# A change to a kernel

A Trainium2 kernel in raw Bass. Each change is traced through the code before it is run; then its result is given, and at the end why.

## The inputs

From the reference program:

~~~python
D_MODEL = 1024
BATCH = 1
SEQ = 256
DEPTH = 2
DEC_BATCH = 8
DEC_SEQ = 1
PAST_LEN = 2048
PAGE_SIZE = 128
N_EVEN = (DEPTH + 1) // 2
N_ODD = DEPTH // 2
MIX_A = D_MODEL // 2
MIX_B = D_MODEL - MIX_A
HG_HEAD_DIM = 128
HG_HEADS = MIX_A // HG_HEAD_DIM
GDN_HEAD_DIM = 128
GDN_HEADS = MIX_B // GDN_HEAD_DIM
GDN_CONV = 4
POOL_WINDOWS = (2, 4, 8, 16)
POOL_GROUPS = len(POOL_WINDOWS)
POOL_GROUP_DIM = D_MODEL // POOL_GROUPS
POOL_BUF = max(POOL_WINDOWS) - 1
D_FF = ((8 * D_MODEL // 3 + 127) // 128) * 128
IN_EVEN = 4 * MIX_A + 4 * MIX_B + 2 * GDN_HEADS
HG_CHUNK = 32
GDN_CHUNK = 64
EPS = 1e-6
kernel_name = 'hybrid_hgrn2_gdn_pool_decoder_step'
~~~

The reference program's inputs, by name, type and shape:

~~~text
x_prompt: float32 [1, 256, 1024]
x_sample: float32 [8, 1, 1024]
state_hgrn: float32 [1, 8, 4, 128, 128]
state_gdn: float32 [1, 8, 4, 128, 128]
state_gdn_conv: float32 [1, 8, 3, 1536]
state_pool: float32 [1, 8, 15, 1024]
hgrn_lb: float32 [1, 512]
w_in_even: float32 [1, 1024, 4104]
hgrn_norm_w: float32 [1, 128]
gdn_conv_w: float32 [1, 4, 1536]
gdn_a_log: float32 [1, 4]
gdn_dt_bias: float32 [1, 4]
gdn_norm_w: float32 [1, 128]
w_out_even: float32 [1, 1024, 1024]
pool_w_in: float32 [1, 1024, 1024]
pool_w_group: float32 [1, 4, 256, 256]
pool_scale: float32 [1, 1024]
norm_ffn1: float32 [2, 1024]
ffn1_w_gate: float32 [2, 1024, 2816]
ffn1_w_up: float32 [2, 1024, 2816]
ffn1_w_down: float32 [2, 2816, 1024]
norm_mix: float32 [2, 1024]
norm_ffn2: float32 [2, 1024]
ffn2_w_gate: float32 [2, 1024, 2816]
ffn2_w_up: float32 [2, 1024, 2816]
ffn2_w_down: float32 [2, 2816, 1024]
final_norm: float32 [1024]
~~~

## The kernel

This version passes the check below. Parts that the changes do not touch are left out, as marked.

~~~python
from contextlib import ExitStack
import numpy as np
import concourse.bass as bass
from concourse import mybir
F32 = mybir.dt.float32
F32R = mybir.dt.float32r
BF16 = mybir.dt.bfloat16
U16 = mybir.dt.uint16
ALU = mybir.AluOpType
ACT = mybir.ActivationFunctionType
P = 128
EPS = 1e-6
# ... lines 13 to 19 left out
HEADS, DH = 4, 128
# ... lines 21 to 32 left out
READ = {1: 4, 2: 5, 4: 6, 5: 7}
# ... lines 34 to 47 left out
def build(nc, A, O_):
# ... lines 49 to 55 left out
    with ctx:
# ... lines 57 to 138 left out
        KV3 = sb("KV3", [P, 2, 3, 32])
        KM = sb("KM", [96, HEADS, P], F32R)
        VM = sb("VM", [96, NSAMP, P], F32R)
        fold = sb("fold", [P, 32])
        headm = sb("headm", [96, HEADS])
# ... lines 144 to 152 left out
        ps = ctx.enter_context(nc.psum_tensor("ps", [P, 8, 512], F32))
# ... lines 154 to 168 left out
        def st(name):
            if name not in stage_sem:
                stage_sem[name] = sem(name)
            return stage_sem[name]
        PROW = VN[:, 0:2, :].rearrange("p i n -> p (i n)")[:, 0:KD * 23]
        block = ctx.enter_context(nc.Block())
        rstd2 = rstd[:, :].unsqueeze(1).broadcast_to([P, 2, TOK])
# ... lines 176 to 208 left out
        def both(a, step, l, mixed=False):
# ... lines 210 to 272 left out
        def even_scalar(act, tick, link, norm, root):
# ... lines 274 to 277 left out
            def tap0(c0):
                act.wait_ge(p_ready, c0 // 2 + 2 if c0 == 8 else (2 if c0 == 4 else 4))
                for c in range(c0, c0 + 4):
                    w = C_CONV + (CONV - 1) * CT + c
                    ins = A.activation(conv_acc(c), PT[:, 16 + c, 0:PROMPT], ACT.Identity, scale=par[:, w:w + 1])
# ... lines 283 to 285 left out
            slots(2, 6)
            tap0(4)
            slots(6, 7)
            act.wait_ge(st("gate_rows"), 1)
            A.activation(GB[:, 6, :], GB[:, 7, :], ACT.Sigmoid).then_inc(st("gate_act"), 1)
            link(A.activation(GB[:, 1, :], GB[:, 0, :], ACT.Abs))
            link(A.activation(GB[:, 3, :], GB[:, 1, :], ACT.Exp, scale=-1.0))
            slots(7, 8)
            A.activation(ab8[:, 2:3], ab8[:, 1:2], ACT.Exp)
            A.activation(GB[:, 4, :], GB[:, 3, :], ACT.Ln, bias=1.0).then_inc(st("gate_act"), 1)
            slots(8, 10)
            tap0(0)
            slots(10, 14)
            tap0(8)
            act.wait_ge(st("conv"), 1)
            for g in range(2):
                for c in range(CH):
                    A.activation(C[:, 4 * g:4 * g + 4, c * P:(c + 1) * P], conv_sums(g, c), ACT.Silu)
            A.activation(C[:, 0:8, PROMPT:TOK], C[:, 0:8, PROMPT:TOK], ACT.Silu).then_inc(st("conv_silu"), 1)
            slots(14, 15)
            act.wait_ge(st("tok_T"), 1)
            A.copy(SMALL[:, 0:32], ps[:, 6, 0:32]).then_inc(st("gb_tok"), 1)
            act.wait_ge(st("conv_silu"), 1)
            A.activation(hn[:, :, :], C[:, 0:8, :], ACT.Square).then_inc(st("norm_sq"), 1)
            slots(15, 16)
            act.wait_ge(st("gb_rows_mm"), 1)
            A.activation(SMALL[:, 96:128], ps[:, 7, 0:32], ACT.Exp)
            A.copy(SMALL[:, 128:160], ps[:, 7, 32:64]).then_inc(st("bs"), 1)
            act.wait_ge(st("cum_mm"), 2)
            A.activation(QE[:, :, :], psA[:, 4:8, :], ACT.Exp)
            A.activation(SMALL[:, 64:68], psA[:, 0:4, P - 1], ACT.Exp)
            A.activation(SMALL[:, 68:72], psA[:, 4:8, 0], ACT.Exp).then_inc(st("ebl"), 1)
            slots(16, 18)
            act.wait_ge(st("ncum"), 1)
            A.activation(SMALL[:, 48:56], SMALL[:, 40:48], ACT.Exp, scale=-1.0).then_inc(st("ebt"), 1)
            act.wait_ge(st("dec_diff"), 1)
            A.activation(DEC[:, :, :], DEC[:, :, :], ACT.Exp).then_inc(st("dec_exp"), 1)
            act.wait_ge(st("norm_ss"), 1)
            A.activation(RN[:, 0:HALF], ps[:, 7, 0:HALF], ACT.Sqrt, bias=eps[:, 0:1]).then_inc(st("norm_root"), 1)
            slots(18, 22)
            act.wait_ge(st("conv"), 2)
            for c in range(CH):
                A.activation(C[:, 8:12, c * P:(c + 1) * P], conv_sums(2, c), ACT.Silu)
            A.activation(C[:, 8:12, PROMPT:TOK], C[:, 8:12, PROMPT:TOK], ACT.Silu).then_inc(st("conv_silu"), 1)
            def decay_state(j):
                act.wait_ge(st(f"samp_in{j if j < 6 else j - 6}"), 16 if j < 6 else 32)
                h = j % 4
                for b in range(NSAMP):
                    col = SMALL[:, 96 + 8 * h + b:97 + 8 * h + b] if j < 4 else GG[:, h, PROMPT + b:PROMPT + b + 1]
                    ins = A.activation(SV(j)[:, b, :], SV(j)[:, b, :], ACT.Identity, scale=col)
                ins.then_inc(st("samp_dec"), 1)
            act.wait_ge(st("bs"), 1)
            for j in range(4):
                decay_state(j)
                slots(22 + j, 23 + j)
            act.wait_ge(p_ready, 10)
            act.wait_ge(st("conv"), 2)
            act.wait_ge(st("crow"), 1)
            qa, fa = PT[:, 0:4, :], PT[:, 4:8, :]
            qpv = QP.rearrange("p (h t) -> p h t", h=4)
            ksv = KS.rearrange("p (h t) -> p h t", h=4)
            A.activation(GG[:, :, :], fa, ACT.Sigmoid).then_inc(st("hg_g"), 1)
            A.activation(ksv, fa[:, :, 0:PROMPT], ACT.Sigmoid, scale=-1.0)
            A.activation(SMALL[:, 192:224].rearrange("p (h b) -> p h b", h=4), fa[:, :, PROMPT:TOK],
                         ACT.Sigmoid, scale=-1.0)
            slots(26, 27)
            act.wait_ge(st("tiles_T"), 1)
            A.copy(VT[:, :, :], psB).then_inc(st("tiles_copied"), 1)
            slots(27, 28)
            A.activation(qpv, qa[:, :, 0:PROMPT], ACT.Silu)
            A.activation(SMALL[:, 224:256].rearrange("p (h b) -> p h b", h=4), qa[:, :, PROMPT:TOK],
                         ACT.Silu).then_inc(st("hg_in"), 1)
            slots(28, 30)
            act.wait_ge(st("samp_read"), 1)
            A.copy(READS, ps[:, 6, :]).then_inc(st("read_rows"), 1)
            slots(30, 31)
            act.wait_ge(st("tiles_T"), 3)
            act.wait_ge(st("hg_in"), 1)
            A.copy(HVT, psD).then_inc(st("tiles_copied"), 1)
            act.wait_ge(st("samp_vn"), 1)
# ... lines 366 to 371 stand in the diff
                act.wait_ge(st("samp_read"), y + 2)
                A.copy(HREADS[y], ps[:, 7, 0:128]).then_inc(st("read_rows"), 1)
            for l in range(1, LEVELS):
                act.wait_ge(st("inv_x"), l)
                if l == 1:
                    act.wait_ge(st("inv"), 1)
                A.copy(X, psX).then_inc(st("inv_xc"), 1)
                if l > 1:
                    act.wait_ge(st("inv_u"), l - 1)
                    for side, bank in ((0, psV), (1, psT)):
                        if l < LEVELS - 1:
                            ins = A.copy(tiles(UP, l, side), tiles(bank, l, side))
                        else:
                            ins = A.copy(U[:, 4 * side:4 * side + 4, :], bank)
                    ins.then_inc(st("inv"), 1)
                if l == 3:
                    act.wait_ge(p_ready, 16)
                    gates[0]()
                if l == 1:
                    act.wait_ge(st("kv3"), 1)
                    A.copy(KVH[:, 0, :], SMALL[:, 192:224])
                    A.copy(KVH[:, 1, :].rearrange("p (h b) -> p h b", h=4), PT[:, 8:12, PROMPT:TOK])\
                        .then_inc(st("kv_hi"), 1)
                if l == LEVELS - 1:
                    gates[1]()
                    read_rows(1)
                    act.wait_ge(st("gates"), 1)
                    A.activation(PT[:, 12:16, :], PT[:, 12:16, :], ACT.Identity, scale=par[:, C_HGN:C_HGN + 1])
                    A.activation(PT[:, 28:32, :], PT[:, 28:32, :], ACT.Identity, scale=par[:, C_GDN:C_GDN + 1])\
                        .then_inc(st("gates"), 1)
                if l in READ:
                    decay_state(READ[l])
                if l == 4:
                    read_rows(0)
            act.wait_ge(st("s1_mm"), 1)
            A.copy(S1[:, :, :], psA[:, 0:4, :]).then_inc(st("s1"), 1)
            act.wait_ge(st("tiles_T"), 5)
            A.copy(HKT, psC).then_inc(st("tiles_copied"), 1)
            act.wait_ge(st("hs_mm"), 1)
            A.copy(HS1, ps[:, 2, :]).then_inc(st("hs1"), 1)
            A.activation(RN2[0:1, 0:1], eps[0:1, 0:1], ACT.Sqrt)
            act.wait_ge(st("ho_mm"), 1)
            act.wait_ge(st("norm_ss"), 1)
            A.activation(hn[:, 0:4, 0:PROMPT], psC.rearrange("p (h c) t -> p h (c t)", h=4), ACT.Square)
            act.wait_ge(st("so"), 2)
            A.activation(hn[:, 0:4, PROMPT:TOK], O[:, 0:4, PROMPT:TOK], ACT.Square).then_inc(st("norm_sq"), 1)
            act.wait_ge(st("norm_ss"), 2)
            act.wait_ge(st("qk_n"), 2)
            A.activation(RN[:, 0:HALF], ps[:, 2, 0:HALF], ACT.Sqrt, bias=eps[:, 0:1], scale=1.0 / DH).then_inc(st("norm_root"), 1)
            samples_stored(act, (4, 5))
            def round_o(tiles):
                for k in tiles:
                    act.wait_ge(st("o_norm"), k + 1)
                    A.copy(x_hi[:, k, :], O[:, k, :]).then_inc(st("o_hi"), 1)
            round_o(range(2))
            act.wait_ge(st("o_mm"), 1)
            for c in range(CH):
                A.activation(hn[:, 4:8, c * P:(c + 1) * P], psA[:, 4 * c:4 * c + 4, :], ACT.Square)
            A.activation(hn[:, 4:8, PROMPT:TOK], O[:, 4:8, PROMPT:TOK], ACT.Square).then_inc(st("norm_sq"), 1)
            round_o(range(2, 4))
            act.wait_ge(st("norm_ss"), 3)
            A.activation(RN2[:, 0:HALF], ps[:, 6, 0:HALF], ACT.Sqrt, bias=eps[:, 0:1], scale=1.0 / DH).then_inc(st("norm_root"), 1)
            tick(S_WOUT)
            round_o(range(4, KD))
            for q in range(8):
                if q:
                    tick(S_WOUT + q)
                if q in (3, 4):
                    norm(2, range(2 * q - 6, 2 * q - 4))
            norm(2, range(4, 8))
        def odd_scalar(act, tick, norm, root):
            tick(S_PIN)
            root(4)
            for q in range(1, 4):
                tick(S_PIN + q)
            for q in range(4, 8):
                tick(S_PIN + q)
            norm(5, range(4))
            tick(S_FFN[3])
            norm(5, range(4, KD))
        @block.scalar
        def _(act):
# ... lines 454 to 470 left out
            def scaled(n, d):
                out = parts(n)[0][:, d, :] if n < 6 else XH[:, d * TOK:(d + 1) * TOK]
                nc.scalar.activation(out, x[:, d, :], ACT.Identity,
                                     scale=par[:, 8 * n + d:8 * n + d + 1]).then_inc(xwhi_done, 1)
# ... lines 475 to 540 left out
            nc.scalar.activation(seed[:, :], eps[:, 0:1], ACT.Identity)
# ... lines 542 to 585 left out
            for c in range(CH):
                act.wait_ge(st("y_T"), 2 * c + 1)
                nc.scalar.activation(PTf[:, c * D:c * D + 512], ps[:, 2 + 2 * c, :], ACT.Identity,
                                     scale=rinv[:, c:c + 1]).then_inc(st("y_ok0"), 1)
# ... lines 590 to 593 left out
        def even_vector(dve, tick, link, residual, weighted, root_inverse):
# ... lines 595 to 622 left out
            V.tensor_tensor(WAB[:, :, 0:8], WAB[:, :, 0:8], par[:, 8:16].unsqueeze(2).broadcast_to([P, KD, 8]), ALU.mult)\
# ... lines 624 to 658 left out
            def wall(j):
                return par[:, C_CONV + j * CT:C_CONV + (j + 1) * CT].unsqueeze(2).broadcast_to([P, CT, NSAMP])
# ... lines 661 to 673 left out
            for y in range(2):
                ins = V.tensor_tensor(SMALL[0:8, 256 + 32 * y:288 + 32 * y].rearrange("p (h b) -> p h b", h=4),
                                      GB[:, 5 + y, PROMPT:TOK].unsqueeze(1).broadcast_to([8, 4, NSAMP]),
                                      ident[0:8, 4 * y:4 * y + 4].unsqueeze(2).broadcast_to([8, 4, NSAMP]), ALU.mult)
# ... lines 678 to 684 left out
            slots(15, 16)
            evacuate(7)
            link(tap(8, 1))
            tap(8, 0).then_inc(st("conv"), 1)
            dve.wait_ge(st("gb_tok"), 1)
            tokv = SMALL[:, 0:32].rearrange("p (c y j) -> p c y j", c=2, y=2)
            beta = SMALL[:, 56:64]
            V.tensor_copy(beta.rearrange("p (c h) -> p c h", c=2), tokv[:, :, 1, 4:8])
            link(V.tensor_scalar(SMALL[:, 72:80].rearrange("p (c h) -> p c h", c=2), tokv[:, :, 1, 4:8], -1.0,
                                 None, ALU.mult))
            dve.wait_ge(st("cum_mm"), 1)
            V.tensor_scalar(SMALL[:, 40:48], ps[:, 6, 32:40], -1.0, None, ALU.mult).then_inc(st("ncum"), 1)
            dve.wait_ge(st("ncum"), 1)
            dve.wait_ge(st("ebl"), 1)
            dve.wait_ge(st("conv_silu"), 1)
            for i in range(8):
                ins = V.tensor_scalar(DEC[:, i, :], psA[:, i, :], SMALL[:, 40 + i:41 + i], 0.0, ALU.add, ALU.min)
            ins.then_inc(st("dec_diff"), 1)
            slots(16, 18)
            dve.wait_ge(st("norm_root"), 1)
            link(V.reciprocal(RN[:, 0:HALF], RN[:, 0:HALF]))
            V.tensor_scalar(RN[:, 0:HALF], RN[:, 0:HALF], qscale[:, 0:1], None, ALU.mult).then_inc(st("norm_r"), 1)
            slots(18, 19)
            for y, t0 in ((0, 4), (1, 0)):
                dve.wait_ge(st("norm_bc"), y + 1)
                V.tensor_tensor(C[:, t0:t0 + 4, :], C[:, t0:t0 + 4, :], ps[:, 4:8, 0:TOK], ALU.mult)\
                    .then_inc(st("qk_n"), 1)
                slots(19 + y, 20 + y)
            dve.wait_ge(st("dec_exp"), 1)
            V.tensor_copy(SMALL[:, 80:84], DEC[:, 0:4, P - 1])
            link(V.tensor_copy(SMALL[:, 84:88], DEC[:, 4:8, 0]))
            def by_chunk(a):
                return a[:, :, :].rearrange("p (c h) n -> p c h n", c=CH)
            def masks(a):
                return a[:, :, :].unsqueeze(2).broadcast_to([P, CH, 4, P])
            link(V.tensor_tensor(by_chunk(AT), by_chunk(DEC), masks(strict),
                                 ALU.mult))
            link(V.tensor_tensor(by_chunk(DEC), by_chunk(DEC), masks(causal),
                                 ALU.mult))
            slots(21, 24)
            dve.wait_ge(st("gram_mm"), 1)
            for i in range(8):
                ins = V.scalar_tensor_tensor(AT[:, i, :], psA[:, i, :], SMALL[:, 72 + i:73 + i], AT[:, i, :],
                                             ALU.mult, ALU.mult)
            link(ins)
            V.tensor_tensor(AT[:, 0:4, :], AT[:, 0:4, :], AT[:, 4:8, :], ALU.add).then_inc(st("gdn_in"), 1)
            slots(24, 25)
            dve.wait_ge(st("gram_mm"), 2)
            V.tensor_tensor(DEC[:, :, :], DEC[:, :, :], psB, ALU.mult).then_inc(st("gdn_in"), 1)
            slots(25, 26)
            dve.wait_ge(st("ebl"), 1)
            dve.wait_ge(st("qk_n"), 2)
            V.tensor_tensor(QE[:, :, :], QE[:, :, :], C[:, 0:4, P:2 * P], ALU.mult).then_inc(st("gdn_in"), 1)
            smp = slice(PROMPT, TOK)
            def hb(ap):
                return ap.rearrange("p (h b) -> p h b", h=4)
            vn, kq, tmp2 = WV[:, 0, :], WV[:, 1, :], WV[:, 2, :]
            V.tensor_tensor(hb(kq), C[:, 4:8, smp], C[:, 0:4, smp], ALU.mult).then_inc(st("samp_kq"), 1)
            dve.wait_ge(st("qk_zero"), 1)
            for bh in range(2):
                for y in range(2):
                    ins = V.tensor_copy(QK4[:, :, bh, :, 2 * bh + y],
                                        C[:, 4 * y:4 * y + 4, PROMPT + 4 * bh:PROMPT + 4 * bh + 4])
            ins.then_inc(st("qk4"), 1)
            rd = ps[:, 6, :].rearrange("p (h bl m) -> p h bl m", h=4, bl=4)[:, :, :, 0:4]\
                .rearrange("p h bl (bh y) -> p h bh bl y", bh=2)
            rdq = SMALL[:, 352:384]
            def hbb(ap):
                return ap.rearrange("p h (bh bl) -> p h bh bl", bh=2)
            def kv_parts(y, keys, values):
                dve.wait_ge(st("kv_hi"), y + 1)
                if y:
                    dve.wait_ge(st("kv_T"), 1)
                hi = KVH[:, :, :].bitcast(F32)
                k3, v3 = KV3[:, 0], KV3[:, 1]
                V.tensor_copy(k3[:, 0:2, :], hi[:, 0, :].unsqueeze(1).broadcast_to([P, 2, 32]))
                V.tensor_copy(v3[:, 0:3:2, :], hi[:, 1, :].unsqueeze(1).broadcast_to([P, 2, 32]))
                V.tensor_tensor(hb(k3[:, 2, :]), keys, hb(hi[:, 0, :]), ALU.subtract)
                V.tensor_tensor(hb(v3[:, 1, :]), values, hb(hi[:, 1, :]), ALU.subtract).then_inc(st("kv3"), 1)
            def kv_rows(y):
# ... lines 765 to 772 stand in the diff
            idb = ident[:, :].unsqueeze(1).broadcast_to([P, 8, P])
            def mask(m, n=4):
                return lvl[:, m, :].bitcast(U16).unsqueeze(1).broadcast_to([P, n, P])
            def halves(m, l, side, n=4):
                return half_cols(lvl[:, m, :].bitcast(U16), l, side).unsqueeze(1).broadcast_to([P, n, P >> (l + 1), 1 << l])
            def parts_of(bank, l):
                v = bank.rearrange("p h (c j r) -> p h c j r", c=CH, r=1 << l)
                return v[:, :, 0], v[:, :, 1]
            def merge(a, l, bank):
                c0, c1 = parts_of(bank, l)
                V.copy_predicated(tiles(a[:, 4:8, :], l, 0), halves(LEVELS + l, l, 0), c0)
                return V.copy_predicated(tiles(a[:, 0:4, :], l, 1), halves(l, l, 1), c1)
            def merge_att(l):
                return V.copy_predicated(tiles(ATT, l, 1),
                                         halves(l, l, 1, 8),
                                         tiles(psC, l, 1))
            dve.wait_ge(st("conv_rows_out"), 16)
            V.tensor_copy(T[:, :, :], idb)
            slots(26, 27)
            link(V.tensor_copy(UP, idb[:, 0:4, :]))
            slots(27, 28)
            dve.wait_ge(st("gdn_in"), 1)
            for side, m in ((0, LEVELS), (1, 0)):
                ins = V.copy_predicated(tiles(UP, 1, side), halves(m, 1, side), tiles(AT[:, 0:4, :], 1, side))
            ins.then_inc(st("inv"), 1)
            slots(28, 29)
            dve.wait_ge(st("tiles_T"), 2)
            V.copy_predicated(T[:, 4:8, :], mask(LEVELS), psX)
            V.copy_predicated(T[:, 0:4, :], mask(0), psX).then_inc(st("inv_tc"), 1)
            slots(29, 30)
            dve.wait_ge(st("hg_in"), 1)
            link(V.tensor_scalar(SMALL[:, 224:256], SMALL[:, 224:256], DH ** -0.5, None, ALU.mult))
            V.tensor_tensor(WV[:, 3, :], SMALL[:, 192:224], SMALL[:, 224:256], ALU.mult).then_inc(st("samp_kq"), 1)
            link(V.scalar_tensor_tensor(QG.rearrange("p (h t) -> p h t", h=4), QP.rearrange("p (h t) -> p h t", h=4),
                                        DH ** -0.5, GG[:, :, 0:PROMPT], ALU.mult, ALU.mult))
            V.tensor_scalar(QP, QP, DH ** -0.5, None, ALU.mult).then_inc(st("hg_q"), 1)
            dve.wait_ge(st("qk_zero"), 2)
            hq = SMALL[:, 224:256].rearrange("p (y z bh bl) -> p y z bh bl", y=2, z=2, bh=2)
            for z in range(2):
                for bh in range(2):
                    ins = V.tensor_copy(HQ4[:, :, z, bh, :, 2 * z + bh], hq[:, :, z, bh, :])
            ins.then_inc(st("qk4"), 1)
            rdh = SMALL[:, 256:288].rearrange("p (y z bh bl) -> p y z bh bl", y=2, z=2, bh=2)
            def read_columns(y):
                dve.wait_ge(st("read_T"), y + 2)
                V.tensor_copy(rdh[:, y].rearrange("p z bh bl -> p (z bh) bl"),
                              ps[:, 7, 256 + 128 * y:384 + 128 * y].rearrange("p (bl m) -> p m bl", bl=4)[:, 0:4, :])\
                    .then_inc(st("qk4"), 1)
            evacuate(14)
            V.memset(ATT[:, :, :], 0.0).then_inc(st("hg_merge"), 1)
            dve.wait_ge(st("read_T"), 1)
            V.tensor_copy(hbb(hb(rdq)), rd[:, :, :, :, 0])
            link(V.tensor_tensor(hbb(hb(tmp2)), hbb(C[:, 8:12, smp]), rd[:, :, :, :, 1], ALU.subtract))
            V.tensor_tensor(vn, tmp2, SMALL[:, 128:160], ALU.mult).then_inc(st("samp_vn"), 1)
            kv_parts(0, C[:, 4:8, smp], hb(vn))
            g = GG[:, :, 0:PROMPT]
            def level_update(l):
                half = 1 << l
                n = 1024 // (2 * half)
                if l == 0:
                    gv = g.rearrange("p h (j two) -> p h j two", two=2)
                    lb, rb = gv[:, :, :, 0], gv[:, :, :, 1]
                    q4 = QG.rearrange("p (h j two) -> p h j two", h=4, two=2)[:, :, :, 1]
                    k4 = KS.rearrange("p (h j two) -> p h j two", h=4, two=2)[:, :, :, 0]
                else:
                    tv = total(l - 1).rearrange("p (j two) -> p j two", two=2)
                    q4 = QG.rearrange("p (j two r) -> p j two r", two=2, r=half)[:, :, 1, :]
                    k4 = KS.rearrange("p (j two r) -> p j two r", two=2, r=half)[:, :, 0, :]
                    lb = tv[:, :, 0].unsqueeze(2).broadcast_to([P, n, half])
                    rb = tv[:, :, 1].unsqueeze(2).broadcast_to([P, n, half])
                V.tensor_tensor(k4, k4, rb, ALU.mult).then_inc(st("hg_k"), 1)
                V.tensor_tensor(q4, q4, lb, ALU.mult).then_inc(st("hg_lvl"), 1)
            def new_state(j):
                dve.wait_ge(st("samp_dec"), j + 1)
                dve.wait_ge(st("samp_outer"), j + 1)
                V.tensor_tensor(SV(j), SV(j), psD, ALU.add).then_inc(st("samp_new"), 1)
            kv_rows(0)
            evacuate(15)
            for r in range(LEVELS + 1):
                if 1 <= r < LEVELS:
# ... lines 853 to 860 left out
                if r == LEVELS:
                    dve.wait_ge(st("tiles_T"), 4)
                    read_columns(1)
                    V.tensor_tensor(KT[:, :, :], psA, SMALL[:, 80:88].unsqueeze(2).broadcast_to([P, 8, P]), ALU.mult)\
                        .then_inc(st("kt"), 1)
                    dve.wait_ge(st("vn_mm"), 1)
                    V.tensor_tensor(VN[:, 0:4, :], psB[:, 0:4, :], beta[:, 0:4].unsqueeze(2).broadcast_to([P, 4, P]),
# ... lines 868 to 895 left out
            totc = total(LEVELS - 1).rearrange("p (h c) -> p h c", h=4)[:, :, 1:2].broadcast_to([P, 4, P])
# ... lines 897 to 899 left out
            link(V.tensor_tensor(VN[:, 4:8, :], psA[:, 4:8, :],
                                 SMALL[:, 52:56].unsqueeze(2).broadcast_to([P, 4, P]), ALU.mult))
            V.tensor_tensor(VT[:, 4:8, :], VT[:, 4:8, :], VN[:, 4:8, :], ALU.subtract).then_inc(st("rhs1"), 1)
            dve.wait_ge(st("s1"), 1)
            V.tensor_tensor(S2[:, :, :], S1[:, :, :], SMALL[:, 68:72].unsqueeze(2).broadcast_to([P, 4, P]), ALU.mult)
# ... lines 905 to 909 left out
            V.tensor_tensor(VN[:, 4:8, :], psB[:, 0:4, :], beta[:, 4:8].unsqueeze(2).broadcast_to([P, 4, P]), ALU.mult)\
# ... lines 911 to 970 left out
        def odd_vector(dve, tick, link, residual, root_inverse):
# ... lines 972 to 982 left out
            V.tensor_tensor(SMALL[:, 64:128].rearrange("p (g n) -> p g n", g=4), ps[:, 1, 0:64].rearrange("p (g n) -> p g n", g=4),
                            cnt[:, :, 15:16].broadcast_to([P, 4, 16]), ALU.mult).then_inc(st("hist_sums"), 1)
            end = PAD + PROMPT
            for m, gi in enumerate(GROUPS):
# ... lines 987 to 1007 left out
                V.tensor_tensor(out[:, :, 0:16], win[:, :, 0:16],
                                cnt[:, gi, :].unsqueeze(1).broadcast_to([P, 2, 16]), ALU.mult)
# ... lines 1010 to 1020 left out
        def _(dve):
# ... lines 1022 to 1033 left out
            def residual(scale, ended, n=None, tiles=range(KD)):
                for z in tiles:
                    d = tile_of(n, z)
                    dve.wait_ge(*ended(d))
                    sc = scale if isinstance(scale, float) else scale[:, d:d + 1]
# ... lines 1039 to 1114 left out
            def constants():
# ... lines 1116 to 1120 left out
                nc.vector.tensor_tensor(headm[:, :], f3[:, :, 0], f3[:, :, 1], ALU.add)
                link(nc.vector.tensor_tensor(diagm[:, :], f3[:, 0, :], f3[:, 1, :], ALU.add))
                for b in range(2, NSAMP):
                    if b < 4:
                        nc.vector.tensor_tensor(diagm[:, :], diagm[:, :], f3[:, b, :], ALU.add)
                    ins = nc.vector.tensor_tensor(headm[:, :], headm[:, :], f3[:, :, b], ALU.add)
# ... lines 1127 to 1182 left out
            nc.vector.tensor_tensor(PTf[:, 2 * D:2 * D + KD * NSAMP].rearrange("p (k b) -> p k b", k=KD),
                                    XH[:, :].rearrange("p (k t) -> p k t", k=KD)[:, :, PROMPT:TOK],
                                    rsam[:, :].unsqueeze(1).broadcast_to([P, KD, NSAMP]), ALU.mult).then_inc(st("y_ok1"), 1)
        def even_tensor(pe, mm, three, blk_slot, first_slots, xw_slot):
            tr = nc.tensor.transpose
# ... lines 1188 to 1201 left out
            for k in range(KD):
                j = 32 * (k % 4)
                ins = mm(ps[j:j + 32, 7, 0:TOK], WAB[:, k, :], x[:, k, :], start=k < 4, stop=k > 3)
            ins.then_inc(st("gb_mm"), 1)
            slots(4, 6)
            def rows_of(g):
                return part_sel[:, 24 - 8 * g:56 - 8 * g]
            pe.wait_ge(st("consts"), 2)
            pe.wait_ge(st("gb_parts"), 1)
            mm(ps[0:8, 7, 0:TOK], fold[:, 0:8], RN2[:, :], start=True, stop=True).then_inc(st("gb_mm"), 1)
            slots(6, 14)
            slots(14, 16)
            pe.wait_ge(st("gate_act"), 1)
            pe.wait_ge(st("gate_rows"), 2)
            for c in range(2):
                for y, row in ((0, 5), (1, 6)):
                    ins = tr(ps[:, 6, 16 * c + 8 * y:16 * c + 8 * y + 8], GB[:, row, c * P:(c + 1) * P], ident[0:8, 0:8])
            ins.then_inc(st("tok_T"), 1)
            pe.wait_ge(st("gate_rows"), 3)
            mm(ps[:, 7, 0:64], ones[0:8, :], SMALL[0:8, 256:320], start=True, stop=True).then_inc(st("gb_rows_mm"), 1)
            slots(16, 17)
            pe.wait_ge(st("gb_tok"), 1)
            gt = SMALL[:, 0:32].rearrange("p (c y j) -> p c y j", c=2, y=2)
            for c in range(CH):
                ins = mm(ps[:, 6, 32 + 4 * c:36 + 4 * c], causal[:, c, :], gt[:, c, 0, 0:4], start=True, stop=True)
            ins.then_inc(st("cum_mm"), 1)
            for i, (c, h) in enumerate(ch):
                ins = mm(psA[:, i, :], gt[:, c, 0, h:h + 1].broadcast_to([P, P]), causal[:, c, :], start=True, stop=True)
            ins.then_inc(st("cum_mm"), 1)
            pe.wait_ge(st("norm_sq"), 1)
            pe.wait_ge(st("consts"), 4)
            pe.wait_ge(st("bs"), 1)
            for y in range(2):
                for i in range(2):
                    for h in range(4):
                        ins = mm(ps[32 * h:32 * h + 32, 7, 0:HALF], rows_of(2 * y + i),
                                 hn[:, 4 * y + h, i * HALF:(i + 1) * HALF], start=y + i == 0, stop=y + i == 2)
            ins.then_inc(st("norm_ss"), 1)
            slots(17, 20)
            pe.wait_ge(st("norm_r"), 1)
            pe.wait_ge(st("dec_diff"), 1)
            pe.wait_ge(st("ebl"), 1)
            pe.wait_ge(st("ncum"), 1)
            for y, t0 in ((0, 4), (1, 0)):
                if y:
                    pe.wait_ge(st("qk_n"), 1)
                for h in range(4):
                    rows = slice(32 * h, 32 * h + 32)
                    for i in range(2):
                        one = 32 * h + 4 * t0 + 8 * i
                        ins = mm(ps[:, 4 + h, i * HALF:(i + 1) * HALF], ident[rows, one:one + 1].broadcast_to([32, P]),
                                 RN[rows, 0:HALF], start=True, stop=True)
                ins.then_inc(st("norm_bc"), 1)
                slots(20 + y, 21 + y)
            pe.wait_ge(st("qk_n"), 2)
            for i, (c, h) in enumerate(ch):
                kk = C[:, 4 + h, c * P:(c + 1) * P]
                ins = mm(psA[:, i, :], kk, kk, start=True, stop=True)
            ins.then_inc(st("gram_mm"), 1)
            for i, (c, h) in enumerate(ch):
                ins = mm(psB[:, i, :], C[:, 4 + h, c * P:(c + 1) * P], C[:, h, c * P:(c + 1) * P], start=True,
                         stop=True)
            ins.then_inc(st("gram_mm"), 1)
            slots(22, 26)
            pe.wait_ge(st("gdn_in"), 2)
            pe.wait_ge(st("conv_silu"), 2)
            for i, (c, h) in enumerate(ch):
                ins = tr(psB[:, i, :], C[:, 8 + h, c * P:(c + 1) * P], ident[:, :])
            ins.then_inc(st("tiles_T"), 1)
            slots(26, 27)
            pe.wait_ge(st("gdn_in"), 1)
            for i in range(8):
                ins = tr(psA[:, i, :], AT[:, i, :], ident[:, :])
            ins.then_inc(st("tiles_T"), 1)
            def key_query(y):
                pe.wait_ge(st("samp_kq"), y + 1)
                mm(ps[:, 7, 128 + 32 * y:160 + 32 * y], ones[:, :], WV[:, 1 + 2 * y, :], start=True, stop=True)\
                    .then_inc(st("samp_kq_mm"), 1)
            def kv_rows(y):
                pe.wait_ge(st("kv3"), y + 1)
                if y:
                    pe.wait_ge(st("kv_rows"), 1)
                for z in range(2):
                    ins = tr(ps[0:96, 7, 256 + 128 * z:384 + 128 * z], KV3[:, z].rearrange("p a b -> p (a b)"),
                             ident[:, :])
                ins.then_inc(st("kv_T"), 1)
            slots(27, 28)
            pe.wait_ge(st("tiles_copied"), 1)
            key_query(0)
            slots(28, 29)
            pe.wait_ge(st("samp_dec"), 4)
            pe.wait_ge(st("qk4"), 1)
            for h in range(4):
                for bh in range(2):
                    for bl in range(4):
                        ins = mm(ps[32 * bl:32 * bl + 4, 6, h * P:(h + 1) * P], QK4[:, h, bh, bl, :],
                                 SV(h)[:, 4 * bh + bl, :], start=bh == 0, stop=bh == 1)
            ins.then_inc(st("samp_read"), 1)
            slots(29, 30)
            pe.wait_ge(st("read_rows"), 1)
            for h in range(4):
                ins = tr(ps[:, 6, h * P:(h + 1) * P], READS[:, h * P:(h + 1) * P], ident[:, :])
            ins.then_inc(st("read_T"), 1)
            slots(30, 31)
            pe.wait_ge(p_ready, 15)
            for i, (h, c) in enumerate(hc):
                ins = tr(psD[:, i, :], PT[:, 8 + h, c * P:(c + 1) * P], ident[:, :])
            ins.then_inc(st("tiles_T"), 1)
            slots(31, 32)
            kv_rows(0)
            def read_back(y):
                pe.wait_ge(st("read_rows"), y + 2)
                tr(ps[:, 7, 256 + y * P:256 + (y + 1) * P], HREADS[y], ident[:, :]).then_inc(st("read_T"), 1)
            for r in range(LEVELS + 1):
                inverse = 1 <= r < LEVELS
                if r == 1:
                    pe.wait_ge(p_ready, 16)
                if inverse:
                    pe.wait_ge(st("inv_tc"), r)
                    for h in range(4):
                        ins = mm(psX[:, h, :], AT[:, h, :], both(T[:, 4 + h, :], (1 << r) - 512, r), start=True, stop=True)
                    ins.then_inc(st("inv_x"), 1)
                if 2 <= r < LEVELS:
                    for c, bank in ((1, psV), (0, psT)):
                        for h in range(4):
                            ins = tr(bank[:, h, :], T[:, 4 * (1 - c) + h, :], ident[:, :])
                    ins.then_inc(st("inv_u"), 1)
                if r == LEVELS:
                    pe.wait_ge(st("inv"), LEVELS)
                    for i, (c, h) in enumerate(ch):
                        ins = tr(psA[:, i, :], C[:, 4 + h, c * P:(c + 1) * P], ident[:, :])
                    ins.then_inc(st("tiles_T"), 1)
                    read_back(1)
                    for h in range(4):
                        ins = mm(psB[:, h, :], U[:, 4 + h, :], VT[:, h, :], start=True, stop=True)
                    ins.then_inc(st("vn_mm"), 1)
                if r == 0:
                    pe.wait_ge(st("hg_q"), 1)
                    pe.wait_ge(st("tiles_copied"), 2)
                else:
                    pe.wait_ge(st("hg_merge"), r + 1)
                    if r > 1:
                        pe.wait_ge(st("hg_lvl"), r - 1)
                def attention(lo, hi):
                    for i in range(lo, hi):
                        ins = mm(psC[:, i, :], KS[:, i * P:(i + 1) * P], (QG if r else QP)[:, i * P:(i + 1) * P], start=True,
                                 stop=True)
                    return ins
                attention(0, 4)
                if inverse:
                    pe.wait_ge(st("inv_xc"), r)
                    pe.wait_ge(st("inv"), r)
                    for h in range(4):
                        if r < LEVELS - 1:
                            ins = mm(psT[:, h, :], UP[:, h, :], X[:, h, :], start=True, stop=True)
                        else:
                            ins = mm(psT[:, h, :], X[:, h, :], both(U[:, h, :], 512 + (1 << r), r, True), start=True,
                                     stop=True)
                    ins.then_inc(st("inv_t"), 1)
                attention(4, 8).then_inc(st("hg_att"), 1)
                if r == 5:
                    read_back(0)
                if r == 2:
                    key_query(1)
                    kv_rows(1)
                pe.wait_ge(st("kv_rows"), r // 4 + 1)
                if r in (4, 6):
                    y = r // 6
                    pe.wait_ge(st("samp_dec"), 6 + 2 * y)
                    pe.wait_ge(st("qk4"), 2 + y)
                    for z in range(2):
                        for bh in range(2):
                            for bl in range(4):
                                ins = mm(ps[32 * bl:32 * bl + 4, 7, 0:P], HQ4[:, y, z, bh, bl, :],
                                         SV(4 + 2 * y + z)[:, 4 * bh + bl, :], start=z + bh == 0, stop=z + bh == 2)
# ... lines 1377 to 1382 stand in the diff
                ins.then_inc(st("samp_outer"), 1)
            pe.wait_ge(st("kt"), 1)
            pe.wait_ge(st("vn"), 1)
            for h in range(4):
                ins = mm(psA[:, h, :], KT[:, h, :], VN[:, h, :], start=True, stop=True)
            ins.then_inc(st("s1_mm"), 1)
            pe.wait_ge(st("hg_k"), LEVELS)
            pe.wait_ge(st("hg_merge"), LEVELS + 2)
            for i in range(8):
                ins = tr(psC[:, i, :], KS[:, i * P:(i + 1) * P], ident[:, :])
            ins.then_inc(st("tiles_T"), 1)
            pe.wait_ge(st("s1"), 1)
            for h in range(4):
                ins = mm(psA[:, 4 + h, :], C[:, 4 + h, P:2 * P], S1[:, h, :], start=True, stop=True)
            ins.then_inc(st("s1_mm"), 1)
            pe.wait_ge(st("tiles_copied"), 3)
            pe.wait_ge(st("samp_new"), 8)
            for y in range(2):
                for h in range(4):
                    ins = mm(ps[:, 2 + y, h * P:(h + 1) * P], HKT[:, 2 * h + y, :], HVT[:, 2 * h + y, :], start=True,
                             stop=True)
                ins.then_inc(st("hs_mm"), 1)
            pe.wait_ge(st("rhs1"), 1)
            for h in range(4):
                ins = mm(psB[:, h, :], U[:, h, :], VT[:, 4 + h, :], start=True, stop=True)
            ins.then_inc(st("vn_mm"), 1)
            pe.wait_ge(st("hs1"), 1)
            pe.wait_ge(st("hg_lvl"), LEVELS)
            for h in range(4):
                mm(psC[:, 2 * h, :], HVT[:, 2 * h, :], ATT[:, 2 * h, :], start=True, stop=True)
                q1 = QG[:, (2 * h + 1) * P:(2 * h + 2) * P]
                mm(psC[:, 2 * h + 1, :], HS1[:, h * P:(h + 1) * P], q1, start=True, stop=False)
                ins = mm(psC[:, 2 * h + 1, :], HVT[:, 2 * h + 1, :], ATT[:, 2 * h + 1, :], start=False, stop=True)
            ins.then_inc(st("ho_mm"), 1)
            def mean_squares(y, bank):
                pe.wait_ge(st("norm_sq"), y + 2)
                for i in range(2):
                    for h in range(4):
                        ins = mm(ps[32 * h:32 * h + 32, bank, 0:HALF], rows_of(i),
                                 hn[:, 4 * y + h, i * HALF:(i + 1) * HALF], start=i == 0, stop=i == 1)
                ins.then_inc(st("norm_ss"), 1)
            def factors(y, f):
                pe.wait_ge(st("norm_r"), y + 2)
                for h in range(4):
                    rows = slice(32 * h, 32 * h + 32)
                    for i in range(2):
                        row = 32 * h + 8 * i
                        ins = mm(ps[:, 4 * y + h, i * HALF:(i + 1) * HALF], ident[rows, row:row + 1].broadcast_to([32, P]),
                                 f[rows, 0:HALF], start=True, stop=True)
                ins.then_inc(st("norm_bc"), 1)
            pe.wait_ge(st("vn"), 2)
            pe.wait_ge(st("gdn_in"), 3)
            for h in range(4):
                mm(psA[:, h, :], VN[:, h, :], DEC[:, h, :], start=True, stop=True)
            for h in range(4):
                if h == 1:
                    mean_squares(0, 2)
                mm(psA[:, 4 + h, :], S1[:, h, :], QE[:, h, ::-1], start=True, stop=False)
                ins = mm(psA[:, 4 + h, :], VN[:, 4 + h, :], DEC[:, 4 + h, ::-1], start=False, stop=True)
            ins.then_inc(st("o_mm"), 1)
            pe.wait_ge(st("hs2"), 1)
            pe.wait_ge(st("o_gated"), 1)
            factors(0, RN[:, :])
            pe.wait_ge(st("so"), 2)
            for h in range(4):
                ins = mm(psB[:, 4 + h, :], KT[:, 4 + h, :], VN[:, 4 + h, :], start=True, stop=True)
            ins.then_inc(st("s2_mm"), 1)
            for q, (n, half) in enumerate(WO):
                s = S_WOUT + q
                pe.wait_ge(lo_done, s + 1)
                if q == 0:
                    pe.wait_ge(st("o_norm"), 2)
                for k4 in range(4):
                    k = 4 * half + k4
                    if (q, k4) == (0, 1):
                        mean_squares(1, 6)
                    if (q, k4) == (1, 2):
                        pe.wait_ge(st("s2"), 1)
                        pe.wait_ge(st("o_gated"), 2)
                        factors(1, RN2[:, :])
# ... lines 1463 to 1467 left out
        def odd_tensor(pe, mm, three, first_slots, xw_slot):
            tr = nc.tensor.transpose
# ... lines 1470 to 1782 left out
_OUTS = [(1, PROMPT, D), (P, KD * NSAMP), (1, 1, HEADS, DH, DH), (1, 1, HEADS, DH, DH), (P, CT * (CONV - 1 + NSAMP)),
         (P, KD * (PBUF + NSAMP)), (1, NSAMP, HEADS, DH, DH), (1, NSAMP, HEADS, DH, DH), (1, NSAMP, CONV - 2, 3 * MIX),
# ... lines 1785 to 1817 left out
    arrays, ins, outs = {}, [], []
# ... lines 1819 to 1827 left out
~~~

## The check

Each version is built for the chip and then run in the instruction-level simulator with its race detector on. The run must end, and the outputs must be finite and agree with the reference within bounds. A version can fail by a data race, a semaphore race, a deadlock, NaN or inf, wrong values, a read of memory that it has not written, or a refusal by the build. The simulator fills memory that was never written with NaN and refuses most reads of bytes that still belong to an earlier tile.

## Change 1, to the kernel above

~~~diff
--- before.py
+++ after.py
@@ -366,6 +366,10 @@
             A.copy(KVH[:, 0, :].rearrange("p (h b) -> p h b", h=4), C[:, 4:8, PROMPT:TOK])
             A.copy(KVH[:, 1, :], WV[:, 0, :]).then_inc(st("kv_hi"), 1)
             slots(31, 32)
+            act.wait_ge(st("kv_T"), 1)
+            for h in range(HEADS):
+                ins = A.activation(KM[:, h, :], ps[0:96, 7, 256:384], ACT.Identity, scale=headm[:, h:h + 1])
+            ins.then_inc(st("km"), 1)
             gates = [lambda: A.activation(PT[:, 12:16, :], PT[:, 12:16, :], ACT.Sigmoid),
                      lambda: A.activation(PT[:, 28:32, :], PT[:, 28:32, :], ACT.Silu).then_inc(st("gates"), 1)]
             def read_rows(y):
@@ -765,8 +769,9 @@
                 dve.wait_ge(st("kv_T"), y + 1)
                 if y:
                     dve.wait_ge(st("samp_outer"), 4)
-                V.tensor_tensor(KM[:, :, :], ps[0:96, 7, 256:384].unsqueeze(1).broadcast_to([96, HEADS, P]),
-                                headm[:, :].unsqueeze(2).broadcast_to([96, HEADS, P]), ALU.mult)
+                if y:
+                    V.tensor_tensor(KM[:, :, :], ps[0:96, 7, 256:384].unsqueeze(1).broadcast_to([96, HEADS, P]),
+                                    headm[:, :].unsqueeze(2).broadcast_to([96, HEADS, P]), ALU.mult)
                 V.tensor_tensor(VM[:, :, :], ps[0:96, 7, 384:512].unsqueeze(1).broadcast_to([96, NSAMP, P]),
                                 diagm[:, :].unsqueeze(2).broadcast_to([96, NSAMP, P]), ALU.mult)\
                     .then_inc(st("kv_rows"), 1)
@@ -1377,6 +1382,8 @@
                     ins.then_inc(st("samp_read"), 1)
                 if r:
                     pe.wait_ge(st("samp_new"), r)
+                else:
+                    pe.wait_ge(st("km"), 1)
                 vm = VM[:, :, :].rearrange("p b n -> p (b n)")
                 for y in range(2):
                     ins = mm(ps[:, 2 + y, :], KM[:, r % 4, :], vm[:, 512 * y:512 * (y + 1)], start=True, stop=True)
~~~

### Trace

1. The diff, in order.
   - Scalar queue, after `slots(31, 32)`: a wait on `kv_T` >= 1, four activations from `ps[0:96, 7, 256:384]` into `KM[:, h, :]` scaled by `headm[:, h:h + 1]`, and an increment of a new semaphore `km`.
   - Vector `kv_rows(y)`: the `KM` product now runs only for y = 1. The `VM` product from `ps[0:96, 7, 384:512]` stays for both.
   - Tensor queue, before the outer products: at r = 0 a wait on `km` >= 1.

2. Values and operands. The old product gave `KM[p, h, n] = ps[p, 7, 256+n] * headm[p, h]`. Each activation computes scale times input, with one scale per partition, for h = 0..3. All operands start at partition 0 and cover 96 partitions; input and output have 128 columns each. ScalarE may read PSUM and write SBUF, and `KVH`, bitcast to F32 when read back, is already filled by ScalarE copies. The values agree.

3. Is `headm` written before ScalarE reads it? VectorE builds it in `constants()`. The wait on `kv_T` >= 1 follows the PE's `kv3` >= 1, incremented by VectorE in `kv_parts(0, ...)`, which needs `samp_vn` work. The full position of `constants()` is left out. Nothing printed points to a late write.

4. Does the new wait close a cycle? For `kv_T` = 1, PE runs `kv_rows(0)`, waiting on `kv3` >= 1. VectorE increments that after `kv_hi` >= 1, which ScalarE increments before `slots(31, 32)`. PE also waits on `p_ready` 15, from `evacuate(14)`, placed before `kv_parts`. VectorE's `evacuate(15)` comes after its own `kv_rows(0)`, which already waited on `kv_T` 1. ScalarE's slot 31 work precedes the new wait. PE then waits for `km` at r = 0, after having incremented `kv_T`. No cycle appears.

5. Reuse of `KM`. At r = 0 PE needs `kv_rows` >= 1 and `km` >= 1, so both halves are present. At r = 1, 2, 3 it reads `KM[:, r, :]`, with `km` already seen. VectorE's y = 1 write waits on `kv_T` >= 2 and `samp_outer` >= 4, after the reads of r = 3. At r = 4 PE needs `kv_rows` >= 2; at r = 7 the index is 3 again and the data is the second set. The semaphore `km` has one incrementer, from 0 to 1. The SBUF side closes.

6. Can PE write bank 7 while ScalarE reads it? The next printed PE writes there are `key_query(1)` and `kv_rows(1)` at r = 2, behind the r = 0 wait on `km`. That closes too.

7. What orders ScalarE against VectorE on bank 7? ScalarE waits on `kv_T` >= 1, then reads columns 256:384 of partitions 0..95. VectorE's `kv_rows(0)` waits on `kv_T` >= 1, then reads columns 384:512 of the same partitions. Both lie in the 2 KiB of bank 7, quadrants 0 to 2. VectorE does not wait on `km`; ScalarE does not wait on `kv_rows`. Only PE joins them, afterwards.

8. Do two reads of disjoint columns matter? The Trainium skill's PSUM page says that ScalarE and VectorE together on one bank and quadrant raise `PSUM_COLLISION`, read against read and disjoint columns included, and that colliding readers mostly get wrong data. Separate column ranges therefore give no shelter.

9. Would the two overlap? VectorE streams 8 * 128 = 1024 elements per partition, about 1 µs at 0.96 GHz. ScalarE runs four activations of 128 columns. Both queues are released by the same increment if they already stand at it; ScalarE's remaining work before it is slot 31, which PE passes too. Overlap is likely, and no edge excludes it.

10. Does other code keep this discipline? Before `DEC` is formed from `psA`, VectorE waits on `ebl`, the increment ending ScalarE's reads of `psA`; PE waits on `bs` and `gb_tok` before touching other columns of banks 7 and 6. The old y = 0 path had both reads on VectorE alone, so this pair is new.

11. Weighing: values, `KM` reuse and progress hold up. The unordered ScalarE and VectorE reads of bank 7 remain, first met at the first key and value rows. The forecast is a PSUM bank conflict; the remaining doubt is whether the detector counts two reads.

Verdict before the run: it fails with a data race (chance of passing: 12 in 100).

### Result

The version failed with a data race.

~~~text
PsumBankConflict: PSUM bank conflict (core 0): Activation READ(ps) and the earlier DVE READ(ps) both use PSUM bank 7, partitions 0-31, and nothing orders them: the earlier instruction is DVE instruction #351 and engine Activation is only synchronized with DVE instructions through #350.
Prior Instruction I-2842 : DVE TensorTensor wait:S[kv_T]>=1 out=[dt.float32r@VM_set:[[1024, 96], [1, 1024]]] in=[dt.float32@ps_set+3968:[[4096, 96], [0, 8], [1, 128]], dt.float32@diagm_set:[[8, 96], [1, 8], [0, 128]]] op=AluOpType.mult  update:S[kv_rows]++1
Current Instruction I-1378 : ACT Activation wait:S[kv_T]>=1 out=[dt.float32r@KM_set:[[512, 96], [1, 128]]] in=[dt.float32@ps_set+3840:[[4096, 96], [1, 128]], 0, dt.float32@headm_set:[[4, 96], [1, 1]], 0] func=ActivationFunctionType.Identity 
~~~

## Trying a fix

Step 7 found it. DVE instruction #351 is the `VM` product of `kv_rows(0)`, Activation's is a `KM` read of bank 7; both wait only for `kv_T` >= 1. Making ScalarE wait for `kv_rows` >= 1 orders them without putting a new wait before `evacuate(15)`.

~~~diff
--- before.py
+++ after.py
@@ -368,4 +368,5 @@
             slots(31, 32)
             act.wait_ge(st("kv_T"), 1)
+            act.wait_ge(st("kv_rows"), 1)
             for h in range(HEADS):
                 ins = A.activation(KM[:, h, :], ps[0:96, 7, 256:384], ACT.Identity, scale=headm[:, h:h + 1])
~~~

The first `kv_rows` increment rides on the `VM` product, so ScalarE reads bank 7 only after it. VectorE reaches that product after `kv_hi` >= 1 and `kv_T` >= 1, neither of which needs `km`, so no cycle arises. The second increment follows the counted one on VectorE's queue. VectorE's printed later reads of bank 7 lie behind PE's wait for `km`. A left-out VectorE access of bank 7 soon after `kv_rows(0)` is the remaining risk. Chance of passing: 87 in 100.

The patched version passed the check.

The run confirms that the wait on `kv_rows` >= 1 removes the reported conflict, closes no cycle and uncovers no second fault. The patch cures the fault, and the four `KM` products stay on ScalarE. They now start only after the `VM` product, so the two reads can no longer run side by side. The forecast left open a VectorE access in left-out lines; the detector reported no conflict from one. A simulator pass settles nothing about the chip.

## Why change 1 failed

The rule is in the Trainium skill's PSUM page, and the message agrees: two engines that access one bank and quadrant at the same time collide, even when both only read and their columns are disjoint, and here nothing keeps the two reads apart. Before the change both products stood on VectorE, so these two reads came from one engine. A chip would be harmed whenever the reads overlap in time (not run).

The trace in hindsight. The forecast was right, and steps 7 and 8 decided it. The result settles the doubt of step 11, whether the detector counts two reads. One supporting remark in step 10 is false: "before touching other columns of banks 7 and 6". For bank 7, ScalarE reads columns 0 to 63 before `bs`, and PE then writes `0:HALF`, which starts on those same columns; only the bank 6 case, columns 0 to 31 against 32 to 39, is disjoint. Step 3 rests on left-out lines for the place of `constants()`; in the patched version the wait on `kv_rows` adds a direct order behind VectorE's earlier work. Step 9's likely overlap is an estimate.

To carry over. When one of two PSUM reads moves from VectorE to ScalarE, check that a wait orders the two engines or that they use different banks or quadrants; a shared producer semaphore releases both, and disjoint columns of a bank do not help.
